# A change to a kernel

A Trainium2 kernel in raw Bass for eight cores. Each change is traced through the code before it is run; then its result is given, and at the end why.

## The inputs

From the reference program:

~~~python
D_MODEL = 1024
BATCH = 8
SEQ = 2048
DEPTH = 1
EPS = 1e-6
MLA_HEADS = 8
MLA_NOPE = 64
MLA_ROPE = 32
MLA_VDIM = 64
MLA_Q_RANK = 384
MLA_KV_RANK = 256
MLA_QK = MLA_NOPE + MLA_ROPE
MLA_WIDTH = MLA_HEADS * MLA_VDIM
ROPE_THETA = 10000.0
Q_BLOCK = 128
GLA_HEADS = 4
GLA_DK = D_MODEL // 2
GLA_DV = D_MODEL
GLA_HK = GLA_DK // GLA_HEADS
GLA_HV = GLA_DV // GLA_HEADS
GLA_GATE_RANK = 16
GLA_GATE_NORM = 16.0
GLA_CHUNK = 64
SPLITS = (MLA_Q_RANK, MLA_KV_RANK, MLA_ROPE, MLA_WIDTH,
          GLA_DK, GLA_DK, GLA_DV, GLA_GATE_RANK, GLA_DV,
          D_MODEL, D_MODEL)
D_IN = sum(SPLITS)
def setup_inputs(seed: int = 0) -> dict:
    key = jax.random.key(seed)
    ks = jax.random.split(key, 20)
    def w(k, shape, fan_in):
        return jax.random.normal(k, shape, jnp.float32) * fan_in ** -0.5
    def gain(k, shape):
        return 1.0 + 0.02 * jax.random.normal(k, shape, jnp.float32)
    x = jax.random.normal(ks[0], (BATCH, SEQ, D_MODEL), jnp.float32)
    positions = (jnp.arange(SEQ, dtype=jnp.int32)[None, :]
                 + jax.random.randint(ks[1], (BATCH, 1), 0, 64, dtype=jnp.int32))
    return {
        'x': x,
        'positions': positions,
        'g_in': gain(ks[2], (DEPTH, D_MODEL)),
        'w_in': w(ks[3], (DEPTH, D_MODEL, D_IN), D_MODEL),
        'g_q': gain(ks[4], (DEPTH, MLA_Q_RANK)),
        'w_uq': w(ks[5], (DEPTH, MLA_Q_RANK, MLA_HEADS * MLA_QK), MLA_Q_RANK),
        'g_kv': gain(ks[6], (DEPTH, MLA_KV_RANK)),
        'w_ukv': w(ks[7], (DEPTH, MLA_KV_RANK, MLA_HEADS * (MLA_NOPE + MLA_VDIM)), MLA_KV_RANK),
        'w_gla_gate': w(ks[8], (DEPTH, GLA_GATE_RANK, GLA_DK), GLA_GATE_RANK),
        'b_gla_gate': 0.01 * jax.random.normal(ks[9], (DEPTH, GLA_DK), jnp.float32),
        'g_gla': gain(ks[10], (DEPTH, GLA_HV)),
        'w_proj_mla': w(ks[11], (DEPTH, MLA_WIDTH, D_MODEL), MLA_WIDTH),
        'w_proj_gla': w(ks[12], (DEPTH, GLA_DV, D_MODEL), GLA_DV),
        'w_out': w(ks[13], (DEPTH, D_MODEL, D_MODEL), D_MODEL),
        'g_final': gain(ks[14], (D_MODEL,)),
    }
~~~

## The kernel

This version passes the check below. Parts that the changes do not touch are left out, as marked.

~~~python
import math
import numpy as np
import concourse.bass as bass
import concourse.mybir as mybir
from concourse.bass_utils import run_bass_kernel_spmd
F32 = mybir.dt.float32
BF16 = mybir.dt.bfloat16
I32 = mybir.dt.int32
AF = mybir.ActivationFunctionType
ALU = mybir.AluOpType
DSZ = {F32: 4, BF16: 2, I32: 4}
S = 2048
D = 1024
NT = 16
NC4 = 4
EPS = 1e-6
DIN = 6320
C_CQ, C_CKV, C_KR, C_ZM, C_QG, C_KG, C_VG, C_ALR, C_ZG, C_GM, C_GG = (
    0, 384, 640, 672, 1184, 1696, 2208, 3232, 3248, 4272, 5296)
NXB = 4
NPT = 3
UNITS = 40
SCALE = 96.0 ** -0.5
TWO_PI = 2 * math.pi
C1 = 6.28125
C2 = TWO_PI - C1
class Arena:
    def __init__(self, nc, nbytes):
        self.t = nc.alloc_sbuf_tensor("arena", [128, nbytes // 4], F32)
        self.nbytes = nbytes
        self.top = 0
        self.views = {F32: self.t}
    def at(self, off, dtype, n):
        sz = DSZ[dtype]
        assert off % 4 == 0 and off + n * sz <= self.nbytes, ("SBUF arena overflow", off, n * sz, self.nbytes)
        if dtype not in self.views:
            self.views[dtype] = self.t.bitcast(dtype)
        return self.views[dtype][:, off // sz: off // sz + n]
    def tile(self, dtype, n, align=64):
        off = (self.top + align - 1) // align * align
        self.top = off + n * DSZ[dtype]
        return self.at(off, dtype, n)
class Banks:
    def __init__(self, nc):
        self.full = [nc.alloc_semaphore(f"bank{b}_full") for b in range(8)]
        self.drained = [nc.alloc_semaphore(f"bank{b}_drained") for b in range(8)]
        self.n_full = [0] * 8
        self.n_drained = [0] * 8
        self.of = {}
    def take(self, key, b, drains=1, fills=1):
        before = self.n_drained[b]
        self.n_full[b] += fills
        self.n_drained[b] += drains
        self.of[key] = (b, self.n_full[b], before, self.n_drained[b])
class Engine:
    def __init__(self, e):
        self.e = e
        self.seen = {}
    def wait_ge(self, sem, value):
        if value > self.seen.get(sem.name, 0):
            self.seen[sem.name] = value
            self.e.wait_ge(sem, value)
BLOCKS = ("qg", "kg", "vg0", "vg1", "zg0", "zg1", "zm", "wpm", "gm0", "gm1", "pg0", "gg0", "pg1", "gg1", "wo0", "wo1")
def r3(ap, a):
    return ap.rearrange("p (a b) -> p a b", a=a)
def k3(dram2d):
    return dram2d.rearrange("(kc p) n -> p kc n", p=128)
PIECES = {"lat": 8, "sm": 8, "X1": 3, "X2": 3, "q": 3, "k": 2, "v": 4, "qg": 8, "kg": 8}
def group(key):
    n = PIECES[key[0]]
    return [("F", key, k) for k in range(n)]
def order_front():
    def lat(c, j, k0, k1):
        return group(("lat", c, j))[k0:k1]
    def tensor(s):
        c, i = s // 4 - 1, s % 4
        if c < 0:
            return {1: [("rtr", 0, 0), ("rtr", 0, 1)], 2: [("rtr", 1, 0), ("rtr", 1, 1), ("rtr", 2, 0), ("rtr", 2, 1)],
                    3: [("rtr", 3, 0), ("rtr", 3, 1)]}.get(s, [])
        if c > 3:
            return [("ones", 3, 3), ("ones", 3, 4)] + group(("v", 0, 1))
        if i == 0:
            return group(("sm", c)) + ([("ones", c - 1, 3), ("ones", c - 1, 4)] if c else []) + lat(c, 0, 0, 4)
        first = {9: ("q", 0, 0), 10: ("X1", 0), 11: ("X2", 0), 13: ("k", 0, 0), 14: ("v", 0, 0), 15: ("X1", 1),
                 17: ("q", 0, 1), 18: ("X2", 1), 19: ("k", 0, 1)}
        mine = group(first[s]) if s in first else []
        if i == 1:
            return lat(c, 0, 4, 8) + lat(c, 1, 0, 4) + mine + lat(c, 1, 4, 8)
        if i == 2:
            return lat(c, 2, 0, 6) + mine + [("ones", c, 0)] + lat(c, 2, 6, 8) + lat(c, 3, 0, 4) + [("ones", c, 1)]
        return lat(c, 3, 4, 8) + mine + [("ones", c, 2)] + lat(c, 4, 0, 8)
    def scalar(s):
        c, i = s // 4 - 1, s % 4
        out = {9: [("ev", ("q", 0, 0))], 15: [("ev", ("v", 0, 0))], 17: [("ev", ("q", 0, 1))], 20: [("ev", ("v", 0, 1))]}.get(s, [])
        if i == 0:
            return ([("sq", c - 1, 3), ("sq", c - 1, 4)] if c > 0 else []) + ([("norm", 3, 4)] if c > 3 else []) + out
        if i == 1:
            return ([("norm", c - 1, 4)] if c > 0 else []) + ([("sq", c, 0)] if c >= 0 else []) + out
        if c < 0:
            return out
        if i == 2:
            return [("alr", c), ("sq", c, 1)] + out
        return [("sq", c, 2)] + out + [("norm", c, 2)]
    def vector(s):
        c, i = s // 4 - 1, s % 4
        out = {10: [("ropeA", 0)], 11: [("ropeB", 0)], 12: [("ropeC", 0)], 14: [("ev", ("k", 0, 0))], 15: [("ropeA", 1)],
               18: [("ropeB", 1)], 19: [("ropeC", 1)], 20: [("ev", ("k", 0, 1))]}.get(s, [])
        if i == 0:
            return ([("nlat", c - 1, 2)] if c > 0 else []) + out + ([("nlat", 3, 4)] if c > 3 else [])
        if i == 1:
            return ([("kr", c)] if c >= 0 else []) + ([("nlat", c - 1, 4)] if c > 0 else []) + out
        if c < 0:
            return out
        return ([("krope", c)] if i == 2 else []) + out
    out = [("xs", 0), ("xn", 0), ("xs", 1), ("xn", 1), ("xt", 0), ("sin", 0), ("xs", 2)]
    for s in range(NT + 5):
        pe = tensor(s)
        if s + 1 < NT:
            pe = pe[0:6] + [("xt", s + 1)] + pe[6:]
        x2 = [("xn", s + 2)] if s + 2 < NT else []
        x3 = [("xs", s + 3)] if s + 3 < NT else []
        act = ([("xc", s)] if s < NT else []) + ([("sin", 1)] if s == 0 else [])
        if s >= 4 and s % 4 == 3:
            act += scalar(s)[:-1] + x3 + scalar(s)[-1:]
        else:
            act += scalar(s) + x3
        dve = vector(s)
        out += pe + act + dve[0:1] + x2 + dve[1:]
        if s < 4:
            out += [("rtc",) + g[1:] for g in pe if g[0] == "rtr"]
    return out
def attention_units():
    return [(p, c, hh, k) for p in range(4) for c in range(NC4) for hh in range(2) for k in range(2 * c + 2)]
N_QKG = (5, 7, 8, 12)
def order_attention():
    units = attention_units()
    qkg = [(w, l, c) for c in range(NC4) for l in range(4) for w in ("qg", "kg")]
    out = []
    fill, done, cost, total = [], 0, 0.0, 1.0
    def weight(u):
        p, c, hh, k = units[u]
        return 0.6 + 0.6 if k == 2 * c + 1 else 1.0
    ends = [v for v, (p, c, hh, k) in enumerate(units) if k == 2 * c + 1]
    for u in range(len(units) + 5):
# ... lines 145 to 172 left out
def order_gates():
    chains = [(c, l) for c in range(NC4) for l in range(4)]
    out = []
    for i in range(2 * NT):
        out.append(("vg", i // 2, i % 2))
        if i % 2 == 0:
            j = i // 2
            out += [("gate",) + chains[j], ("gexp",) + chains[j], ("gln",) + chains[j], ("scan",) + chains[j]]
            if j > 0:
                out += [("gexps",) + chains[j - 1], ("gmul",) + chains[j - 1]]
    out += [("gexps",) + chains[-1], ("gmul",) + chains[-1]]
    return out
# ... lines 185 to 205 left out
def order_merge():
    return [(which, m, c) for which in ("ym", "yg") for m in range(8) for c in range(NC4)]
def build_program():
    nc = bass.Bass("TRN2", target_bir_lowering=False)
    def din(name, shape, dt=F32):
        return nc.dram_tensor(name, shape, dt, kind="ExternalInput").ap()
# ... lines 212 to 226 left out
    out_d = nc.dram_tensor("out", [S, D], F32, kind="ExternalOutput").ap()
    A = Arena(nc, 212736)
    psum = nc.alloc_psum_tensor("psum", [128, 4096], F32)
    psum_b = psum.bitcast(BF16)
    B = Banks(nc)
    def bank(i):
        return psum[:, i * 512:(i + 1) * 512]
    def bank2(i):
        return r3(psum[:, i * 512:(i + 2) * 512], 2)
    def bank_b(i):
        return psum_b[:, i * 1024:(i + 1) * 1024]
    hT = r3(A.tile(BF16, 8 * S), 8)
    slots = [A.tile(BF16, 4096) for _ in range(4)]
    off_oT = (A.top + 63) // 64 * 64
    oT = r3(A.tile(BF16, 4 * S), 4)
    junk = A.tile(BF16, D)
    ident_b = A.tile(BF16, 128)
    ident_f = A.tile(F32, 128)
    ones_b = A.tile(BF16, 128)
    maskb = A.tile(BF16, 128)
    mask01 = A.tile(BF16, 128)
    eps_t = A.tile(F32, 1)
    half_t = A.tile(F32, 1)
    mhalf = A.tile(F32, 2)
    lnq_t = A.tile(F32, 1)
    sign_t = A.tile(F32, 1)
    gq_t = A.tile(F32, 3)
    gkv_t = A.tile(F32, 2)
    ggl_t = A.tile(F32, 2)
    nbg_t = A.tile(F32, 4)
    dec = r3(A.tile(F32, 4 * NT), 4)
    posi = A.tile(I32, NT)
    posf = A.tile(F32, NT)
    freqrow = A.tile(F32, 16)
    st0 = A.tile(F32, 3 * NT)
    ss4 = [A.tile(F32, 6) for _ in range(2)]
# ... lines 263 to 265 left out
    o_cq, o_ckv, o_QR, o_wuq, o_wukv, o_qg, o_kg, o_end = 55296, 67584, 75776, 83968, 88576, 92672, 109056, 125440
    assert base + o_end <= A.nbytes, (base + o_end, A.nbytes)
    def at(off, dtype, n):
        return A.at(base + off, dtype, n)
# ... lines 270 to 272 left out
    V = [r3(at(o_V + 6144 * i, BF16, NT * 192), NT) for i in range(2)]
    PT = [r3(at(o_PT + 2048 * i, BF16, 1024), 2) for i in range(NPT)]
# ... lines 275 to 278 left out
    QR = [at(o_QR + 4096 * i, BF16, S) for i in range(2)]
    wuq = r3(at(o_wuq, BF16, 3 * 768), 3)
    wukv = r3(at(o_wukv, BF16, 2 * 1024), 2)
    qgT = r3(at(o_qg, BF16, 4 * S), 4)
    kgT = r3(at(o_kg, BF16, 4 * S), 4)
    cosT = A.at(off_oT, F32, S)
    sinT = A.at(off_oT + 8192, F32, S)
    rep = [at(o_Q + 8192, F32, S), at(o_K + 8192, F32, S)]
    ang = [at(o_QR + 2048 * i, F32, 512) for i in range(4)]
    ang_i = [at(o_QR + 2048 * i, I32, 512) for i in range(4)]
    sq = [at(o_V + 6144 + 1024 * i, BF16, 512) for i in range(4)]
    rtmp = [at(o_V + 10240 + 2048 * i, F32, 512) for i in range(4)]
    krope = at(o_rc, BF16, S)
    krt = [slots[i].bitcast(F32)[:, 1536:2048] for i in range(2)]
    xs = [at(o_qg + 4096 * i, F32, D) for i in range(NXB)]
    xn = [at(o_kg + 2048 * i, BF16, D) for i in range(2)]
    gin_bc = at(o_kg + 4096, F32, D)
    ropet = [at(o_kg + 8192 + 2048 * i, F32, 512) for i in range(4)]
    gA = [at(o_K + 2048 * i, F32, 512) for i in range(2)]
    gB = [at(o_K + 4096 + 2048 * i, F32, 512) for i in range(2)]
    gC = [at(o_K + 8192 + 2048 * i, F32, 512) for i in range(2)]
    rmask = at(o_K + 12288, F32, 512)
    kstt = [r3(at(o_K + 14336 + 512 * i, BF16, 256), 2) for i in range(2)]
    junk2 = [at(o_K + 15360 + 512 * i, BF16, 256) for i in range(2)]
    zu = [at(o_K + 1024 * i, BF16, 512) for i in range(3)]
    vg = r3(at(o_cq, BF16, NT * 1024), NT)
    Sbf = [[r3(at(o_wukv + 2048 * p + 1024 * i, BF16, 512), 2) for i in range(2)] for p in range(2)]
    zgT = r3(at(0, BF16, 8 * S), 8)
    Sst = [r3(at(32768 + 2048 * p, F32, 512), 2) for p in range(2)]
    AmT = [r3(at(36864 + 512 * i, BF16, 256), 2) for i in range(2)]
    kstT = [r3(at(37888 + 512 * i, BF16, 256), 2) for i in range(2)]
# ... lines 310 to 316 left out
    gfin_bc = at(o_cq + 24576, F32, D)
    slots.append(at(o_cq + 28672, BF16, 4096))
    fst = st0
    UN = attention_units()
    FRONT, ATTN, GATES, GLA, MERGE = order_front(), order_attention(), order_gates(), order_gla(), order_merge()
    NU = len(UN)
    ENDS = [u for u, (p, c, hh, k) in enumerate(UN) if k == 2 * c + 1]
    def unit_n0(u):
        p, c, hh, k = UN[u]
        return 256 if k == 2 * c + 1 else 0
    def block_of(u):
        p, c, hh, k = UN[u]
        return (p * NC4 + c) * 2 + hh
    def block_ends(u):
        p, c, hh, k = UN[u]
        return k == 2 * c + 1
    n_misc = 0
    IN_FRONT = [st[1] for st in FRONT if st[0] == "F" and st[2] == 0]
    for st in FRONT + ATTN:
        if st[0] == "xt":
            B.take(st, 2)
        elif st[0] == "rtr":
            B.take(st, n_misc % 2)
            n_misc += 1
        elif st[0] == "ones" and st[2] in (0, 3):
            B.take(("norm",) + (st[1], (2, 4)[st[2] // 3]), 0)
        elif st[0] == "F" and st[2] == 0:
            if st[1][0] == "lat":
                B.take(st[1], 3 + st[1][2])
            elif st[1][0] == "sm":
                B.take(st[1], 1, drains=2)
            elif st[1] in IN_FRONT:
                B.take(st[1], 0 if st[1] in (("q", 0, 0), ("q", 0, 1), ("k", 0, 0)) else 1)
            else:
                B.take(st[1], n_misc % 2)
                n_misc += 1
        elif st[0] == "S":
            B.take(st, 2 + 2 * (st[1] % 2))
        elif st[0] == "PV" and block_ends(st[1]):
            n = block_of(st[1])
            B.take(("O", n), 6 + n % 2, fills=0)
    evac = {}
    for st in GATES:
# ... lines 360 to 365 left out
    for st in GLA:
        if st[0] in ("zg", "zm"):
# ... lines 368 to 379 left out
    for n, st in enumerate(MERGE):
# ... lines 381 to 385 left out
    sem = nc.alloc_semaphore
# ... lines 387 to 391 left out
    W = {}
    def load(name, slot, after, kcn=8):
        n_loads[slot] += 1
        i = BLOCKS.index(name)
        W[name] = (slot, n_loads[slot], r3(slots[slot], kcn), slots[slot], wblk_d[i * 128:(i + 1) * 128, :], after)
    load("qg", 2, None)
    load("kg", 3, None)
    load("vg0", 0, ("lat", 3, 2))
    load("vg1", 1, ("sm", 3))
    load("zg0", 2, ("qg", 3, 3))
    load("zg1", 3, ("kg", 3, 3))
    load("zm", 0, ("vg", NT - 1, 0))
    load("wpm", 1, ("vg", NT - 1, 1), 4)
    load("gm0", 2, ("zg", 3, 3))
    load("gm1", 3, ("zg", 7, 3))
    load("pg0", 4, None)
    load("gg0", 0, ("zm", 3, 3))
    load("pg1", 1, ("y", "ym", 7, 3))
    load("gg1", 2, ("g", "ym", 3, 3))
    wcq = [r3(slots[0][:, 1024 * j:1024 * (j + 1)], 8) for j in range(3)]
    wckv = r3(slots[1][:, 0:2048], 8)
    wsm = r3(slots[1][:, 2048:3072], 8)
    g_const, v_const, g_vones, g_gcon = sem("g_const"), sem("v_const"), sem("g_vones"), sem("g_gcon")
    d_xs = [sem(f"d_xs{i}") for i in range(NXB)]
    d_gin, d_pos, d_small = sem("d_gin"), sem("d_pos"), sem("d_small")
    a_xss, g_xms, g_xrs, v_xn = sem("a_xss"), sem("g_xms"), sem("g_xrs"), sem("v_xn")
    v_ang, a_sin = sem("v_ang"), sem("a_sin")
    a_sq, p_ones, a_lln, a_lrs = sem("a_sq"), sem("p_ones"), sem("a_lln"), sem("a_lrs")
    v_w = sem("v_w")
    v_kr1, v_kr, v_qr = sem("v_kr1"), sem("v_kr"), sem("v_qr")
    d_k0 = [sem(f"d_k0_{c}") for c in range(NC4)]
    d_q0 = [sem(f"d_q0_{c}") for c in range(NC4)]
    d_k1 = sem("d_k1")
    d_q = [None] + [sem(f"d_q{p}") for p in range(1, 4)]
    p_pv, a_rln, a_rc = sem("p_pv"), sem("a_rln"), sem("a_rc")
    d_wga, d_gla = sem("d_wga"), sem("d_gla")
    a_gexp, a_gln, v_scan, a_dec, a_gB, a_gC = (
        sem("a_gexp"), sem("a_gln"), sem("v_scan"), sem("a_dec"), sem("a_gB"), sem("a_gC"))
    v_qmul, v_kmul = sem("v_qmul"), sem("v_kmul")
    v_kst, a_sbf, a_oss, g_oms, g_ors = sem("v_kst"), sem("a_sbf"), sem("a_oss"), sem("g_oms"), sem("g_ors")
    v_zm, g_wg, v_yu, v_mT = sem("v_zm"), sem("g_wg"), sem("v_yu"), sem("v_mT")
    d_gfin = sem("d_gfin")
    d_wout = [sem("d_wout0"), sem("d_wout1")]
    d_xf = [sem(f"d_xf{i}") for i in range(NXB)]
    a_fss, a_fln, a_frs, v_oo = sem("a_fss"), sem("a_fln"), sem("a_frs"), sem("v_oo")
    d_out = [sem("d_out0"), sem("d_out1")]
    def full(key):
        b, n, _, _ = B.of[key]
        return B.full[b], n
    def drained(key):
        b, _, _, after = B.of[key]
        return B.drained[b], after
    def read_once(key):
        b, _, before, _ = B.of[key]
        return B.drained[b], before + 1
    LAST_O = [("O", 30), ("O", 31)]
    LAST_OT = ("ot", 2 * NT - 1)
    def sp_program(engine):
        e = Engine(engine)
        def load_x(t):
            engine.dma_start(out=xs[t % NXB], in_=x_d[t * 128:(t + 1) * 128, :]).then_inc(d_xs[t % NXB], 16)
        engine.dma_start(out=posi, in_=pos_d).then_inc(d_pos, 16)
        load_x(0)
        engine.dma_start(out=gin_bc, in_=gin_d.to_broadcast([128, D])).then_inc(d_gin, 16)
        for t in range(1, NXB):
            load_x(t)
        engine.dma_start(out=gq_t, in_=gq_d).then_inc(d_small, 16)
        engine.dma_start(out=gkv_t, in_=gkv_d).then_inc(d_small, 16)
        for t in range(NXB, NT):
            e.wait_ge(v_xn, t - NXB + 1)
            load_x(t)
        for c in range(NC4):
            sl = slice(c * 512, (c + 1) * 512)
            e.wait_ge(v_kr, c + 1)
            for hf in range(2):
                engine.dma_start(out=Kall[64 + 16 * hf:80 + 16 * hf, 0:2, sl], in_=krope[32 * hf:32 * hf + 16, sl].unsqueeze(1).to_broadcast([16, 2, 512])).then_inc(d_k0[c], 16)
            if c < 2:
                e.wait_ge(v_qr, 2 * c + 2)
                for h in range(2):
                    for hf in range(2):
                        engine.dma_start(out=Qall[64 + 16 * hf:80 + 16 * hf, h, sl], in_=QR[hf][16 * h:16 * h + 16, sl]).then_inc(d_q0[c], 16)
        e.wait_ge(*full(("rtr", 3, 0)))
        e.wait_ge(*full(("rtr", 3, 1)))
        for hf in range(2):
            engine.dma_start(out=Kall[64 + 16 * hf:80 + 16 * hf, 2:4, :], in_=krope[32 * hf:32 * hf + 16, :].unsqueeze(1).to_broadcast([16, 2, S])).then_inc(d_k1, 16)
        for c in range(2, NC4):
# ... lines 478 to 483 left out
        engine.dma_start(out=wga[16:32, :], in_=wgg_d).then_inc(d_wga, 16)
        engine.dma_start(out=nbg_t, in_=bgg_d).then_inc(d_gla, 16)
        engine.dma_start(out=ggl_t, in_=ggla_d).then_inc(d_gla, 16)
# ... lines 487 to 493 left out
        engine.dma_start(out=gfin_bc, in_=gfin_d.to_broadcast([128, D])).then_inc(d_gfin, 16)
        for t in range(NXB):
            engine.dma_start(out=xf[t], in_=x_d[t * 128:(t + 1) * 128, :]).then_inc(d_xf[t], 16)
        for t in range(NT):
# ... lines 498 to 505 left out
            if u < NT:
                engine.dma_start(out=xf[u % NXB], in_=x_d[u * 128:(u + 1) * 128, :]).then_inc(d_xf[u % NXB], 16)
        for k in range(2):
            e.wait_ge(d_out[k], 16 * (NT // 2 + k))
    def pool_program(engine):
        e = Engine(engine)
        TT = engine.tensor_tensor
        def load_slot(name):
            slot, _, _, dst, src, after = W[name]
            if after is not None:
                e.wait_ge(*full(after))
            engine.dma_start(out=dst, in_=src).then_inc(d_slot[slot], 16)
        engine.iota(iota_i, [[1, 128]], base=0, channel_multiplier=-1).then_inc(g_const, 1)
# ... lines 519 to 523 left out
        engine.memset(mhalf, -0.5).then_inc(g_const, 1)
        engine.memset(lnq_t, math.log(128.0 ** -0.5)).then_inc(g_const, 1)
        engine.memset(sign_t, 1.0).then_inc(g_const, 1)
        e.wait_ge(g_const, 22)
        engine.memset(sign_t[0:16, :], -1.0).then_inc(g_const, 1)
        engine.memset(V[0][:, :, 64:128], 1.0).then_inc(g_vones, 1)
        for st in FRONT:
            if st == ("xs", 2):
                engine.dma_start(out=slots[1][:, 2048:3072], in_=wsm_d).then_inc(d_sm, 16)
                for j in range(3):
                    engine.dma_start(out=slots[0][:, 1024 * j:1024 * (j + 1)], in_=wcq_d[:, 1024 * j:1024 * (j + 1)]).then_inc(d_cq[j], 16)
                engine.dma_start(out=slots[1][:, 0:2048], in_=wckv_d).then_inc(d_ckv, 16)
            elif st == ("xs", 6):
                engine.dma_start(out=wuq, in_=r3(wuq_d, 3)).then_inc(d_wuq, 16)
                engine.dma_start(out=wukv, in_=r3(wukv_d, 2)).then_inc(d_wukv, 16)
            elif st == ("xs", 14):
                load_slot("qg")
                load_slot("kg")
            if st[0] == "xs":
                t = st[1]
                ss, ms, rs = (st0[:, 3 * t + k:3 * t + k + 1] for k in range(3))
                e.wait_ge(a_xss, t + 1)
                engine.tensor_scalar(out=ms, in0=ss, scalar1=1.0 / D, scalar2=EPS, op0=ALU.mult, op1=ALU.add).then_inc(g_xms, 1)
                e.wait_ge(g_xms, t + 1)
                TT(out=rs, in0=ms, in1=mhalf[:, 0:1], op=ALU.pow).then_inc(g_xrs, 1)
        e.wait_ge(v_kr, 4)
        e.wait_ge(*full(("norm", 3, 4)))
        for j in range(5):
            e.wait_ge(*drained(("lat", 3, j)))
        engine.memset(V[1][:, :, 64:128], 1.0).then_inc(g_vones, 1)
        load_slot("vg0")
        load_slot("vg1")
        e.wait_ge(*full(("rtr", 3, 0)))
        e.wait_ge(*full(("rtr", 3, 1)))
        e.wait_ge(g_vones, 2)
        engine.memset(wga, 0.0).then_inc(g_gcon, 1)
        e.wait_ge(g_gcon, 1)
        e.wait_ge(d_gla, 32)
        engine.tensor_scalar(out=nbg_t, in0=nbg_t, scalar1=-1.0, scalar2=None, op0=ALU.mult).then_inc(g_gcon, 1)
        load_slot("zg0")
        load_slot("zg1")
        e.wait_ge(p_pv, NU)
        engine.memset(rmask, 1.0).then_inc(g_gcon, 1)
# ... lines 567 to 582 left out
        def gains(name):
            slot, n, w = W[name][0:3]
            e.wait_ge(d_slot[slot], 16 * n)
            for par in range(2):
                half = w.rearrange("p (k two) n -> p k two n", two=2)[:, :, par, :]
                engine.tensor_scalar(out=half, in0=half, scalar1=ggl_t[:, par:par + 1], scalar2=None, op0=ALU.mult).then_inc(g_wg, 1)
        gains("pg0")
        e.wait_ge(v_zm, 16)
        for hf in range(2):
            i = BLOCKS.index(("wo0", "wo1")[hf])
            engine.dma_start(out=woutb[:, hf, :], in_=wblk_d[i * 128:(i + 1) * 128, :]).then_inc(d_wout[hf], 16)
        load_slot("gg1")
        load_slot("pg1")
        gains("pg1")
    def pe_program(engine):
        e = Engine(engine)
        def bank_free(key):
            b, _, before, _ = B.of[key]
            e.wait_ge(B.drained[b], before)
            return b
        def evacuated(key):
            e.wait_ge(*drained(key))
        def weights(name):
            slot, n, w = W[name][0:3]
            e.wait_ge(d_slot[slot], 16 * n)
            return w
        def last_of(key, mm):
            mm.then_inc(full(key)[0], 1)
        def hT_ready(c):
            for t in range(4 * c, 4 * c + 4):
                evacuated(("xt", t))
        def piece(key, k):
            kind = key[0]
            if kind in ("lat", "sm"):
                c = key[1]
                sl = slice(c * 512, (c + 1) * 512)
                if kind == "sm":
                    e.wait_ge(d_sm, 16)
                    w = wsm[:, k, :]
                elif key[2] < 3:
                    e.wait_ge(d_cq[key[2]], 16)
                    w = wcq[key[2]][:, k, :]
                else:
                    e.wait_ge(d_ckv, 16)
                    w = wckv[:, k, (key[2] - 3) * 128:(key[2] - 2) * 128]
                hT_ready(c)
                b = bank_free(key)
                mm = engine.matmul(bank(b), lhsT=w, rhs=hT[:, k, sl], start=(k == 0), stop=(k == 7))
            elif kind in ("X1", "X2"):
                c = key[1]
                c0 = 512 if kind == "X1" else 640
                e.wait_ge(v_w, 3)
                for j in range(3):
                    evacuated(("lat", c, j))
                b = bank_free(key)
                mm = engine.matmul(bank(b), lhsT=wuq[:, k, c0:c0 + 128], rhs=cqT[:, k, c * 512:(c + 1) * 512], start=(k == 0), stop=(k == 2))
            elif kind == "q":
                _, p, c = key
                e.wait_ge(v_w, 3)
                for j in range(3):
                    evacuated(("lat", c, j))
                b = bank_free(key)
                mm = engine.matmul(bank(b), lhsT=wuq[:, k, p * 128:(p + 1) * 128], rhs=cqT[:, k, c * 512:(c + 1) * 512], start=(k == 0), stop=(k == 2))
            elif kind == "k":
                _, p, c = key
                e.wait_ge(v_w, 5)
                for j in range(3, 5):
                    evacuated(("lat", c, j))
                b = bank_free(key)
                mm = engine.matmul(bank(b), lhsT=wukv[:, k, p * 128:(p + 1) * 128], rhs=ckvT[:, k, c * 512:(c + 1) * 512], start=(k == 0), stop=(k == 1))
            elif kind == "v":
                _, p, c = key
                e.wait_ge(v_w, 5)
                for j in range(3, 5):
                    evacuated(("lat", c, j))
                b = bank_free(key)
                t = 4 * c + k
                for kc in range(2):
                    mm = engine.matmul(bank(b)[:, k * 128:(k + 1) * 128], lhsT=ckvT[:, kc, t * 128:(t + 1) * 128],
                                       rhs=wukv[:, kc, 512 + p * 128:640 + p * 128], start=(kc == 0), stop=(kc == 1))
            else:
                _, l, c = key
                w = weights(kind)
                b = bank_free(key)
                mm = engine.matmul(bank(b), lhsT=w[:, k, l * 128:(l + 1) * 128], rhs=hT[:, k, c * 512:(c + 1) * 512], start=(k == 0), stop=(k == 7))
            if k == PIECES[kind] - 1:
                last_of(key, mm)
        n_ones = 0
        for st in FRONT:
            if st[0] == "rtr":
                _, g, idx = st
                e.wait_ge(v_const, 2)
                e.wait_ge(a_sin, 2 * (g // 2) + idx + 1)
                b = bank_free(st)
                for k in range(4):
                    t = 4 * g + k
                    mm = engine.transpose(out=bank(b)[:, k * 128:(k + 1) * 128], in_=rep[idx][:, t * 128:(t + 1) * 128], identity=ident_f)
                last_of(st, mm)
            elif st[0] == "xt":
                t = st[1]
                e.wait_ge(v_xn, t + 1)
                b = bank_free(st)
                for kc in range(8):
                    mm = engine.transpose(out=bank_b(b)[:, kc * 128:(kc + 1) * 128], in_=xn[t % 2][:, kc * 128:(kc + 1) * 128], identity=ident_b)
                last_of(st, mm)
            elif st[0] == "F":
                piece(st[1], st[2])
            elif st[0] == "ones":
                _, c, j = st
                fin = ("norm", c, 2 if j < 3 else 4)
                b = B.of[fin][0]
                e.wait_ge(g_const, 23)
                e.wait_ge(a_sq, 5 * c + j + 1)
                if j in (0, 3):
                    bank_free(fin)
                mm = engine.matmul(bank(b), lhsT=ones_b, rhs=sq[n_ones % 4], start=(j in (0, 3)), stop=(j in (2, 4)))
                n_ones += 1
                mm.then_inc(B.full[b] if j in (2, 4) else p_ones, 1)
        for st in ATTN:
# ... lines 702 to 745 left out
        for st in GATES:
# ... lines 747 to 759 left out
        for st in GLA:
# ... lines 761 to 813 left out
        for st in MERGE:
# ... lines 815 to 843 left out
    def act_program(engine):
        e = Engine(engine)
        def filled(key):
            e.wait_ge(*full(key))
            return B.of[key][0]
        def evacuated(key):
            e.wait_ge(*drained(key))
        e.wait_ge(v_const, 4)
        e.wait_ge(g_const, 23)
        n_sq = 0
        for st in FRONT:
            if st[0] == "xs":
                t = st[1]
                e.wait_ge(d_xs[t % NXB], 16 * (t // NXB + 1))
                e.wait_ge(a_xss, t)
                engine.activation(out=junk, in_=xs[t % NXB], func=AF.Square, accum_out=st0[:, 3 * t:3 * t + 1]).then_inc(a_xss, 1)
            elif st[0] == "sin":
                e.wait_ge(v_ang, 11)
                half = st[1]
                for idx in range(2):
                    src = r3(ang[1][:, idx * 256 + half * 128:idx * 256 + half * 128 + 128], 8).unsqueeze(2).to_broadcast([128, 8, 8, 16])
                    dst = rep[idx][:, half * 1024:(half + 1) * 1024].rearrange("p (t h f) -> p t h f", t=8, h=8)
                    engine.activation(out=dst, in_=src, func=AF.Sin).then_inc(a_sin, 1)
            elif st[0] == "xc":
                t = st[1]
                b = filled(("xt", t))
                engine.activation(out=hT[:, :, t * 128:(t + 1) * 128], in_=r3(bank_b(b), 8), func=AF.Copy).then_inc(B.drained[b], 1)
            elif st[0] == "sq":
                _, c, j = st
                b = filled(("lat", c, j))
                if n_sq >= 4:
                    cc, jj = divmod(n_sq - 4, 5)
                    if jj in (2, 4):
                        e.wait_ge(*full(("norm", cc, jj)))
                    else:
                        e.wait_ge(p_ones, 3 * cc + (0, 1, 1, 2, 2)[jj] + 1)
                engine.activation(out=sq[n_sq % 4], in_=bank(b), func=AF.Square).then_inc(a_sq, 1)
                n_sq += 1
            elif st[0] == "norm":
                _, c, j = st
                b = filled(st)
                i = 0 if j == 2 else 2
                engine.activation(out=rtmp[i], in_=bank(b), func=AF.Ln, scale=1.0 / (384.0 if j == 2 else 256.0), bias=eps_t).then_inc(B.drained[b], 1)
                evacuated(st)
                if c > 0:
                    for jj in range(3) if j == 2 else range(3, 5):
                        evacuated(("lat", c - 1, jj))
                engine.activation(out=rtmp[i + 1], in_=rtmp[i], func=AF.Exp, scale=-0.5).then_inc(a_lrs, 1)
            elif st[0] == "alr":
                c = st[1]
                b = filled(("sm", c))
                e.wait_ge(*read_once(("sm", c)))
                engine.activation(out=alr[:, c * 512:(c + 1) * 512], in_=bank(b)[0:32, :], func=AF.Copy).then_inc(B.drained[b], 1)
            elif st[0] == "ev" and st[1][0] == "q":
                _, p, c = st[1]
# ... lines 899 to 903 left out
            elif st[0] == "ev" and st[1][0] == "v":
# ... lines 905 to 907 left out
                dst = V[0][:, 4 * c:4 * c + 4, :].rearrange("p t (s e) -> p t s e", s=3)[:, :, 0:3:2, :]
                engine.activation(out=dst, in_=bank(b).rearrange("p (t s e) -> p t s e", t=4, s=2), func=AF.Copy).then_inc(B.drained[b], 1)
        for st in ATTN:
            if st[0] == "S":
# ... lines 912 to 916 left out
                elif u == 0:
                    for j in range(5):
                        evacuated(("lat", 3, j))
                engine.activation(out=PT[u % NPT][:, :, n0:512], in_=bank2(b)[:, :, n0:512], func=AF.Exp, scale=SCALE).then_inc(B.drained[b], 1)
            elif st[0] == "rcp":
                n_o = st[1]
# ... lines 923 to 932 left out
                e.wait_ge(p_pv, u + 1)
                engine.activation(out=rc[k][slo:slo + 64, :], in_=bank(b)[slo:slo + 64, :], func=AF.Ln).then_inc(a_rln, 1)
                e.wait_ge(a_rln, n_o + 1)
                engine.activation(out=rc[k][slo:slo + 64, :], in_=rc[k][slo:slo + 64, :], func=AF.Exp, scale=-1.0).then_inc(a_rc, 1)
        e.wait_ge(p_pv, NU)
        e.wait_ge(g_gcon, 2)
        for st in GATES:
            if st[0] == "vg" and evac[st] == "act":
                _, t, hp = st
                b = filled(st)
                engine.activation(out=vg[:, t, hp * 512:(hp + 1) * 512], in_=bank(b), func=AF.Copy).then_inc(B.drained[b], 1)
            elif st[0] == "gexp":
                _, c, l = st
                j = 4 * c + l
                b = filled(("gate", c, l))
                if j >= 2:
                    e.wait_ge(a_gC, j - 1)
                engine.activation(out=gA[j % 2], in_=bank(b), func=AF.Exp, scale=-1.0, bias=nbg_t[:, l:l + 1]).then_inc(B.drained[b], 1)
            elif st[0] == "gln":
                _, c, l = st
                j = 4 * c + l
                evacuated(("gate", c, l))
                if j >= 2:
                    e.wait_ge(v_qmul, j - 1)
                engine.activation(out=gB[j % 2], in_=gA[j % 2], func=AF.Ln, bias=1.0, scale=1.0).then_inc(a_gln, 1)
            elif st[0] == "gexps":
                _, c, l = st
                j = 4 * c + l
                e.wait_ge(v_scan, j + 1)
                engine.activation(out=dec[:, l, 4 * c:4 * c + 4], in_=r3(gA[j % 2], 4)[:, :, 127], func=AF.Exp, scale=-1.0 / 16).then_inc(a_dec, 1)
                engine.activation(out=gB[j % 2], in_=gA[j % 2], func=AF.Exp, scale=-1.0 / 16, bias=lnq_t).then_inc(a_gB, 1)
                if j >= 2:
                    e.wait_ge(v_kmul, j - 1)
                engine.activation(out=gC[j % 2], in_=gA[j % 2], func=AF.Exp, scale=1.0 / 16).then_inc(a_gC, 1)
        n_zm = 0
        for st in GLA:
            if st[0] == "zg":
                _, m, c = st
                b = filled(st)
                engine.activation(out=zgT[:, m, c * 512:(c + 1) * 512], in_=bank(b), func=AF.Silu).then_inc(B.drained[b], 1)
            elif st[0] == "zm":
                b = filled(st)
                if n_zm >= 3:
                    e.wait_ge(v_zm, n_zm - 2)
                engine.activation(out=zu[n_zm % 3], in_=bank(b), func=AF.Silu).then_inc(B.drained[b], 1)
                n_zm += 1
            elif st[0] == "st0":
                u = st[1]
                if u // 2 < NT - 1:
                    b = filled(("kt", u))
                    if u >= 2:
                        filled(("ps", u - 2))
                    engine.activation(out=kstt[u % 2], in_=r3(bank_b(b)[:, 0:256], 2), func=AF.Copy).then_inc(B.drained[b], 1)
            elif st[0] == "st1":
                u = st[1]
                t, p = divmod(u, 2)
                if t < NT - 1:
                    evacuated(("ps", u))
                    if t >= 1:
                        filled(("o", u - 2))
                    engine.activation(out=Sbf[p][(t + 1) % 2].rearrange("p l v -> p (l v)"), in_=Sst[p].rearrange("p l v -> p (l v)"), func=AF.Copy).then_inc(a_sbf, 1)
                b = filled(("o", u))
                if u >= 2:
                    evacuated(("o", u - 2))
                for l in range(2):
                    if u >= 1:
                        e.wait_ge(a_oss, 2 * (u - 1) + l + 1)
                    engine.activation(out=junk2[l], in_=bank(b)[:, l * 256:(l + 1) * 256], func=AF.Square, accum_out=ss4[u % 2][:, l:l + 1]).then_inc(a_oss, 1)
        evacuated(LAST_OT)
        for n, st in enumerate(MERGE):
            b = filled(("g",) + st)
            engine.activation(out=yt[n % 2], in_=bank(b), func=AF.Tanh, scale=0.5).then_inc(B.drained[b], 1)
        for t in range(NT):
            ss, ln, rs = (fst[:, 3 * t + k:3 * t + k + 1] for k in range(3))
            evacuated(("f", t, 0))
            eps = eps_t
            if t == NT - 1:
                engine.activation(out=junk[:, 0:512], in_=xf[t % NXB][:, 0:512], func=AF.Square, accum_out=ss).then_inc(a_fss, 1)
                e.wait_ge(a_fss, t + 1)
                eps = half_t
                engine.activation(out=eps, in_=ss, func=AF.Identity, scale=1.0 / D, bias=eps_t).then_inc(a_fln, 1)
                evacuated(("f", t, 1))
                e.wait_ge(a_fln, t + 1)
                engine.activation(out=junk[:, 512:1024], in_=xf[t % NXB][:, 512:1024], func=AF.Square, accum_out=ss).then_inc(a_fss, 1)
            else:
                evacuated(("f", t, 1))
                engine.activation(out=junk, in_=xf[t % NXB], func=AF.Square, accum_out=ss).then_inc(a_fss, 1)
            last = t // (NT - 1)
            e.wait_ge(a_fss, t + 1 + last)
            engine.activation(out=ln, in_=ss, func=AF.Ln, scale=1.0 / D, bias=eps).then_inc(a_fln, 1)
            e.wait_ge(a_fln, t + 1 + last)
            engine.activation(out=rs, in_=ln, func=AF.Exp, scale=-0.5).then_inc(a_frs, 1)
    def dve_program(engine):
        e = Engine(engine)
        def filled(key):
            e.wait_ge(*full(key))
            return B.of[key][0]
        def evacuated(key):
            e.wait_ge(*drained(key))
        TT, TS, STT, CP = engine.tensor_tensor, engine.tensor_scalar, engine.scalar_tensor_tensor, engine.tensor_copy
        e.wait_ge(g_const, 1)
        TS(out=ident_f, in0=iota_i, scalar1=0, scalar2=None, op0=ALU.is_equal).then_inc(v_const, 1)
        e.wait_ge(v_const, 1)
        CP(out=ident_b, in_=ident_f).then_inc(v_const, 1)
        TS(out=maskb, in0=iota_i, scalar1=0, scalar2=-30000.0, op0=ALU.is_lt, op1=ALU.mult).then_inc(v_const, 1)
        TS(out=mask01, in0=iota_i, scalar1=0, scalar2=None, op0=ALU.is_ge).then_inc(v_const, 1)
# ... lines 1039 to 1049 left out
        e.wait_ge(v_ang, 5)
        STT(out=ang[1], in0=ang[3], scalar=-C1, in1=ang[0], op0=ALU.mult, op1=ALU.add).then_inc(v_ang, 1)
        e.wait_ge(v_ang, 6)
        STT(out=ang[0], in0=ang[3], scalar=-C2, in1=ang[1], op0=ALU.mult, op1=ALU.add).then_inc(v_ang, 1)
        e.wait_ge(v_ang, 7)
        TS(out=ang[2], in0=ang[0], scalar1=math.pi, scalar2=-TWO_PI, op0=ALU.is_gt, op1=ALU.mult)
# ... lines 1056 to 1062 left out
        def rope_first(c):
            sl = slice(c * 512, (c + 1) * 512)
            for idx in range(2):
                evacuated(("rtr", c, idx))
            if c > 0:
                e.wait_ge(v_qr, 2 * c)
            b = filled(("X1", c))
            TT(out=ropet[0], in0=bank(b), in1=cosT[:, sl], op=ALU.mult)
            TT(out=ropet[3], in0=bank(b), in1=sinT[:, sl], op=ALU.mult).then_inc(B.drained[b], 1)
        def rope_second(c):
            sl = slice(c * 512, (c + 1) * 512)
            b = filled(("X2", c))
            TT(out=ropet[1], in0=bank(b), in1=sinT[:, sl], op=ALU.mult)
            TT(out=ropet[2], in0=bank(b), in1=cosT[:, sl], op=ALU.mult).then_inc(B.drained[b], 1)
        def rope_sums(c):
            sl = slice(c * 512, (c + 1) * 512)
            evacuated(("X1", c))
            evacuated(("X2", c))
            TT(out=QR[0][:, sl], in0=ropet[0], in1=ropet[1], op=ALU.subtract).then_inc(v_qr, 1)
            TT(out=QR[1][:, sl], in0=ropet[2], in1=ropet[3], op=ALU.add).then_inc(v_qr, 1)
        def piece_done(key):
# ... lines 1084 to 1098 left out
            elif kind == "v":
# ... lines 1100 to 1105 left out
                CP(out=dst, in_=bank(b).rearrange("p (t s e) -> p t s e", t=4, s=2)).then_inc(B.drained[b], 1)
            elif kind in ("qg", "kg"):
                _, l, c = key
                b = filled(key)
                dst = qgT if kind == "qg" else kgT
                CP(out=dst[:, l, c * 512:(c + 1) * 512], in_=bank(b)).then_inc(B.drained[b], 1)
        for st in FRONT:
            if st[0] == "rtc":
                _, g, idx = st
                b = filled(("rtr", g, idx))
                CP(out=(sinT, cosT)[idx][:, g * 512:(g + 1) * 512], in_=bank(b)).then_inc(B.drained[b], 1)
            elif st[0] == "xn":
                t = st[1]
                rs = st0[:, 3 * t + 2:3 * t + 3]
                e.wait_ge(d_gin, 16)
                e.wait_ge(g_xrs, t + 1)
                if t >= 2:
                    filled(("xt", t - 2))
                STT(out=xn[t % 2], in0=xs[t % NXB], scalar=rs, in1=gin_bc, op0=ALU.mult, op1=ALU.mult).then_inc(v_xn, 1)
            elif st[0] == "nlat":
                _, c, j = st
                e.wait_ge(a_lrs, 2 * c + (1 if j == 2 else 2))
                for jj in range(3) if j == 2 else range(3, 5):
                    dst = (cqT[:, jj, :] if jj < 3 else ckvT[:, jj - 3, :])[:, c * 512:(c + 1) * 512]
                    b = filled(("lat", c, jj))
                    TT(out=dst, in0=bank(b), in1=rtmp[1 if j == 2 else 3], op=ALU.mult).then_inc(B.drained[b], 1)
                if (c, j) == (0, 2):
                    e.wait_ge(d_small, 32)
                    e.wait_ge(d_wuq, 16)
                    for k in range(3):
                        TS(out=wuq[:, k, :], in0=wuq[:, k, :], scalar1=gq_t[:, k:k + 1], scalar2=None, op0=ALU.mult).then_inc(v_w, 1)
                    e.wait_ge(d_wukv, 16)
                    for k in range(2):
                        TS(out=wukv[:, k, :], in0=wukv[:, k, :], scalar1=gkv_t[:, k:k + 1], scalar2=None, op0=ALU.mult).then_inc(v_w, 1)
# ... lines 1140 to 1149 left out
            elif st[0] == "krope":
                c = st[1]
                e.wait_ge(v_kr1, c + 1)
                e.wait_ge(*read_once(("sm", c)))
                STT(out=krope[0:48, c * 512:(c + 1) * 512], in0=krt[1][0:48, :], scalar=sign_t[0:48, :], in1=krt[0][0:48, :], op0=ALU.mult, op1=ALU.add).then_inc(v_kr, 1)
            elif st[0] == "ropeA":
                rope_first(st[1])
# ... lines 1157 to 1162 left out
        for st in ATTN:
# ... lines 1164 to 1173 left out
        for st in GATES:
# ... lines 1175 to 1194 left out
        for st in GLA:
# ... lines 1196 to 1238 left out
            elif st[0] == "st2b":
# ... lines 1240 to 1245 left out
                zsl = zgT[:, 4 * p:4 * p + 4, tb]
                TT(out=zsl, in0=r3(bank_b(b)[:, 0:512], 4), in1=zsl, op=ALU.mult).then_inc(B.drained[b], 1)
        for n, st in enumerate(MERGE):
            which, m, c = st
# ... lines 1250 to 1252 left out
            if which == "ym":
                STT(out=mT[:, m, sl], in0=yt[n % 2], scalar=1.0, in1=bank(b), op0=ALU.add, op1=ALU.mult).then_inc(B.drained[b], 1)
            else:
                STT(out=yu[n % 2], in0=yt[n % 2], scalar=1.0, in1=bank(b), op0=ALU.add, op1=ALU.mult).then_inc(B.drained[b], 1)
                evacuated(("y",) + st)
                evacuated(("y", "ym", m, c))
                TT(out=mT[:, m, sl], in0=mT[:, m, sl], in1=yu[n % 2], op=ALU.add).then_inc(v_mT, 1)
        e.wait_ge(d_gfin, 16)
        for t in range(NT + 1):
            if t < NT:
                e.wait_ge(d_xf[t % NXB], 16 * (t // NXB + 1))
                for hf in range(2):
                    b = filled(("f", t, hf))
                    xh = xf[t % NXB][:, hf * 512:(hf + 1) * 512]
                    STT(out=xh, in0=bank(b), scalar=0.5, in1=xh, op0=ALU.mult, op1=ALU.add).then_inc(B.drained[b], 1)
            if t >= 1:
                u = t - 1
# ... lines 1270 to 1272 left out
                for cols in ([slice(0, D)] if u < NT - 1 else [slice(0, 512), slice(512, D)]):
                    STT(out=oout[u % 2][:, cols], in0=xf[u % NXB][:, cols], scalar=fst[:, 3 * u + 2:3 * u + 3], in1=gfin_bc[:, cols], op0=ALU.mult, op1=ALU.mult).then_inc(v_oo, 1)
    with nc.Block() as block:
        block.tensor(pe_program)
# ... lines 1277 to 1281 left out
_NC_CACHE = {}
# ... lines 1283 to 1298 left out
    def rows(w):
        k, n = w.shape
        return np.ascontiguousarray(w.reshape(k // 128, 128, n).transpose(1, 0, 2).reshape(128, k // 128 * n))
# ... lines 1302 to 1329 left out
~~~

## The check

Each version is built for the chip and then run in the instruction-level simulator with its race detector on. The run must end, and the outputs must be finite and agree with the reference within bounds. A version can fail by a data race, a semaphore race, a deadlock, NaN or inf, wrong values, a read of memory that it has not written, or a refusal by the build. The simulator fills memory that was never written with NaN and refuses most reads of bytes that still belong to an earlier tile.

## Change 1, to the kernel above

~~~diff
--- before.py
+++ after.py
@@ -112,21 +112,18 @@
         if c < 0:
             return out
         return ([("krope", c)] if i == 2 else []) + out
-    out = [("xs", 0), ("xn", 0), ("xs", 1), ("xn", 1), ("xt", 0), ("sin", 0), ("xs", 2)]
-    for s in range(NT + 5):
-        pe = tensor(s)
-        if s + 1 < NT:
-            pe = pe[0:6] + [("xt", s + 1)] + pe[6:]
+    out = [("xs", 0), ("xn", 0), ("xs", 1), ("xn", 1), ("sin", 0), ("xs", 2)]
+    for s in range(NT + 4):
+        pe = tensor(s + 1)
         x2 = [("xn", s + 2)] if s + 2 < NT else []
         x3 = [("xs", s + 3)] if s + 3 < NT else []
-        act = ([("xc", s)] if s < NT else []) + ([("sin", 1)] if s == 0 else [])
-        if s >= 4 and s % 4 == 3:
-            act += scalar(s)[:-1] + x3 + scalar(s)[-1:]
+        act, dve = scalar(s + 1), vector(s + 1)
+        if act and act[-1][0] == "norm" and act[-1][2] == 2:
+            act = act[:-1] + x3 + act[-1:]
         else:
-            act += scalar(s) + x3
-        dve = vector(s)
+            act = ([("sin", 1)] if s == 0 else []) + act + x3
         out += pe + act + dve[0:1] + x2 + dve[1:]
-        if s < 4:
+        if s < 3:
             out += [("rtc",) + g[1:] for g in pe if g[0] == "rtr"]
     return out
 def attention_units():
@@ -291,7 +288,7 @@
     krope = at(o_rc, BF16, S)
     krt = [slots[i].bitcast(F32)[:, 1536:2048] for i in range(2)]
     xs = [at(o_qg + 4096 * i, F32, D) for i in range(NXB)]
-    xn = [at(o_kg + 2048 * i, BF16, D) for i in range(2)]
+    xn = [slots[2][:, D * i:D * (i + 1)] for i in range(NXB)]
     gin_bc = at(o_kg + 4096, F32, D)
     ropet = [at(o_kg + 8192 + 2048 * i, F32, 512) for i in range(4)]
     gA = [at(o_K + 2048 * i, F32, 512) for i in range(2)]
@@ -333,9 +330,7 @@
     n_misc = 0
     IN_FRONT = [st[1] for st in FRONT if st[0] == "F" and st[2] == 0]
     for st in FRONT + ATTN:
-        if st[0] == "xt":
-            B.take(st, 2)
-        elif st[0] == "rtr":
+        if st[0] == "rtr":
             B.take(st, n_misc % 2)
             n_misc += 1
         elif st[0] == "ones" and st[2] in (0, 3):
@@ -414,6 +409,7 @@
     g_const, v_const, g_vones, g_gcon = sem("g_const"), sem("v_const"), sem("g_vones"), sem("g_gcon")
     d_xs = [sem(f"d_xs{i}") for i in range(NXB)]
     d_gin, d_pos, d_small = sem("d_gin"), sem("d_pos"), sem("d_small")
+    d_hT = [sem(f"d_hT{i}") for i in range(NXB)]
     a_xss, g_xms, g_xrs, v_xn = sem("a_xss"), sem("g_xms"), sem("g_xrs"), sem("v_xn")
     v_ang, a_sin = sem("v_ang"), sem("a_sin")
     a_sq, p_ones, a_lln, a_lrs = sem("a_sq"), sem("p_ones"), sem("a_lln"), sem("a_lrs")
@@ -457,9 +453,11 @@
             load_x(t)
         engine.dma_start(out=gq_t, in_=gq_d).then_inc(d_small, 16)
         engine.dma_start(out=gkv_t, in_=gkv_d).then_inc(d_small, 16)
-        for t in range(NXB, NT):
-            e.wait_ge(v_xn, t - NXB + 1)
-            load_x(t)
+        for t in range(NT):
+            e.wait_ge(v_xn, t + 1)
+            engine.dma_start(out=hT[:, :, t * 128:(t + 1) * 128], in_=xn[t % NXB], transpose=True).then_inc(d_hT[t % NXB], 16)
+            if t + NXB < NT:
+                load_x(t + NXB)
         for c in range(NC4):
             sl = slice(c * 512, (c + 1) * 512)
             e.wait_ge(v_kr, c + 1)
@@ -536,9 +534,6 @@
             elif st == ("xs", 6):
                 engine.dma_start(out=wuq, in_=r3(wuq_d, 3)).then_inc(d_wuq, 16)
                 engine.dma_start(out=wukv, in_=r3(wukv_d, 2)).then_inc(d_wukv, 16)
-            elif st == ("xs", 14):
-                load_slot("qg")
-                load_slot("kg")
             if st[0] == "xs":
                 t = st[1]
                 ss, ms, rs = (st0[:, 3 * t + k:3 * t + k + 1] for k in range(3))
@@ -546,6 +541,10 @@
                 engine.tensor_scalar(out=ms, in0=ss, scalar1=1.0 / D, scalar2=EPS, op0=ALU.mult, op1=ALU.add).then_inc(g_xms, 1)
                 e.wait_ge(g_xms, t + 1)
                 TT(out=rs, in0=ms, in1=mhalf[:, 0:1], op=ALU.pow).then_inc(g_xrs, 1)
+        load_slot("kg")
+        for i in range(NXB):
+            e.wait_ge(d_hT[i], 16 * (NT // NXB))
+        load_slot("qg")
         e.wait_ge(v_kr, 4)
         e.wait_ge(*full(("norm", 3, 4)))
         for j in range(5):
@@ -609,8 +608,8 @@
         def last_of(key, mm):
             mm.then_inc(full(key)[0], 1)
         def hT_ready(c):
-            for t in range(4 * c, 4 * c + 4):
-                evacuated(("xt", t))
+            for i in range(NXB):
+                e.wait_ge(d_hT[i], 16 * (c + 1))
         def piece(key, k):
             kind = key[0]
             if kind in ("lat", "sm"):
@@ -677,13 +676,6 @@
                 for k in range(4):
                     t = 4 * g + k
                     mm = engine.transpose(out=bank(b)[:, k * 128:(k + 1) * 128], in_=rep[idx][:, t * 128:(t + 1) * 128], identity=ident_f)
-                last_of(st, mm)
-            elif st[0] == "xt":
-                t = st[1]
-                e.wait_ge(v_xn, t + 1)
-                b = bank_free(st)
-                for kc in range(8):
-                    mm = engine.transpose(out=bank_b(b)[:, kc * 128:(kc + 1) * 128], in_=xn[t % 2][:, kc * 128:(kc + 1) * 128], identity=ident_b)
                 last_of(st, mm)
             elif st[0] == "F":
                 piece(st[1], st[2])
@@ -864,10 +856,6 @@
                     src = r3(ang[1][:, idx * 256 + half * 128:idx * 256 + half * 128 + 128], 8).unsqueeze(2).to_broadcast([128, 8, 8, 16])
                     dst = rep[idx][:, half * 1024:(half + 1) * 1024].rearrange("p (t h f) -> p t h f", t=8, h=8)
                     engine.activation(out=dst, in_=src, func=AF.Sin).then_inc(a_sin, 1)
-            elif st[0] == "xc":
-                t = st[1]
-                b = filled(("xt", t))
-                engine.activation(out=hT[:, :, t * 128:(t + 1) * 128], in_=r3(bank_b(b), 8), func=AF.Copy).then_inc(B.drained[b], 1)
             elif st[0] == "sq":
                 _, c, j = st
                 b = filled(("lat", c, j))
@@ -1119,8 +1107,8 @@
                 rs = st0[:, 3 * t + 2:3 * t + 3]
                 e.wait_ge(d_gin, 16)
                 e.wait_ge(g_xrs, t + 1)
-                if t >= 2:
-                    filled(("xt", t - 2))
+                if t >= NXB:
+                    e.wait_ge(d_hT[t % NXB], 16 * (t // NXB))
                 STT(out=xn[t % 2], in0=xs[t % NXB], scalar=rs, in1=gin_bc, op0=ALU.mult, op1=ALU.mult).then_inc(v_xn, 1)
             elif st[0] == "nlat":
                 _, c, j = st
~~~

### Trace

1. The diff, in order.
   - `order_front`: `xt` and `xc` leave; the loop becomes `range(NT + 4)` and uses `tensor(s + 1)`, `scalar(s + 1)`, `vector(s + 1)`; `rtc` now follows for `s < 3`.
   - `xn`: from two buffers at `o_kg` to `NXB` = 4 views of `slots[2]`, 1024 bf16 each.
   - Banks: `xt` no longer takes bank 2.
   - Semaphores: new `d_hT[0..3]`.
   - `sp_program`: 16 transposing DMAs `xn[t % NXB]` to `hT`, interleaved with `load_x`.
   - `pool_program`: the loads of `qg` and `kg` move after the FRONT loop; `qg` waits on `d_hT`.
   - `hT_ready`: waits on `d_hT` in place of bank 2's drains.
   - PE `xt` and ACT `xc` branches removed.
   - DVE `xn`: the guard becomes `if t >= NXB: e.wait_ge(d_hT[t % NXB], 16 * (t // NXB))`; the STT below it is a context line.

2. The front order. Does dropping slot 0 lose any step? `tensor(0)` has c = -1 and its dictionary has keys 1, 2, 3 only; `scalar(0)` and `vector(0)` are empty as well. The trips s = 0..19 now give arguments 1..20, where the old loop gave 0..20. `rtr` is issued for arguments 1..3, which are s = 0..2, so `s < 3` covers every `rtc`. The test `act[-1][2] == 2` picks the trips with i = 3 and c >= 0, the same ones that `s >= 4 and s % 4 == 3` picked. Nothing is lost.

3. Can the new order deadlock? The group `lat(0)` begins in trip s = 3 and needs token tiles 0..3. `("xn", 3)` is in trip s = 1, so DVE reaches it before any `nlat`. At the last chunk, trip s = 15 (argument 16) needs tiles 12..15, and `("xn", 15)` stands in trip 13. SP at t waits for `v_xn` at t + 1, transposes, then reloads `xs[t % 4]` with tile t + 4. DVE at t = 4 waits for `d_hT[0]` at 16, which the transpose of tile 0 supplies, already issuable after `v_xn` = 1. These waits form no cycle.

4. The semaphore counts of `d_hT`. Each of the four is raised by 16 for t = i, i + 4, i + 8 and i + 12, so it ends at 64. `hT_ready(0)` waits for 16 on all four and `hT_ready(3)` for 64; the Pool wait is `16 * (NT // NXB)` = 64. Can two DMAs on one semaphore be in flight together? Tile 4's transpose waits for `v_xn` at 5, and DVE's step 4 waited for `d_hT[0]` at 16 first. Tile 0's sixteen increments are therefore in before tile 4's start, and no mixed count can satisfy a wait.

5. The transpose operands. Source: 128 partitions of 1024 bf16 in SBUF. Destination: `hT[:, :, t*128:(t+1)*128]`, shape [128, 8, 128] in SBUF, with 256-byte innermost runs. The Trainium skill's DMA page asks for HWDGE, a 2-byte dtype, an SBUF destination, partitions in multiples of 16 and 32-byte alignment; the SP queue, bf16 and the 64-byte-aligned tiles meet these. The page also warns that two transposing streams in flight corrupt each other. All printed transposes are on SP, so there is one stream.

6. The `xs` reuse. `load_x(t + 4)` overwrites `xs[t % 4]` after `v_xn` reaches t + 1. The STT of tile t read it, and that STT waited for `g_xrs`, which follows `a_xss`, so ACT's Square has finished too. That reuse is ordered.

7. The new home of `xn`. `slots[2]` is 4096 bf16, exactly 4 × 1024. The old first filler of `slots[2]` was `load_slot("qg")` at `xs` 14; it now waits for 64 on each `d_hT`, after the last transpose has read. `load_slot("kg")` writes `slots[3]`, which `xn` does not touch; `krt` sits in slots 0 and 1. The move is sound as far as bytes and later loads go.

8. Who writes each `xn` buffer, under which index? The SP line reads `in_=xn[t % NXB]`. The DVE line is `STT(out=xn[t % 2], in0=xs[t % NXB], ...)`. By hand:
   - t = 0: STT writes `xn[0]`; the DMA reads `xn[0]`.
   - t = 1: STT writes `xn[1]`; the DMA reads `xn[1]`.
   - t = 2: STT writes `xn[0]`; the DMA reads `xn[2]`.
   - t = 3: STT writes `xn[1]`; the DMA reads `xn[3]`.
   - t = 15: STT writes `xn[1]`; the DMA reads `xn[3]`.

   The writer uses modulus 2 and the reader modulus 4. No printed line writes `xn[2]` or `xn[3]` before those DMAs.

9. Is the write at t = 2 into `xn[0]` ordered after tile 0's DMA has read it? The old guard, `filled(("xt", t - 2))` from t = 2 on, is removed. The new guard applies only for `t >= NXB`, so t = 2 waits only for `d_gin` and `g_xrs` at 3. `g_xrs` follows from `g_xms`, `a_xss` and `d_xs[2]`; that load of `xs[2]` was issued before tile 0's transpose and says nothing about it. Nothing passes tile 0's `d_hT[0]` back to DVE. The DMA's read of `xn[0]`, which waits only for `v_xn` at 1, and the STT's write of the same bytes are unordered. Tile 3 against tile 1 on `xn[1]` is the same.

10. Do later trips close it? At t = 4 DVE waits for `d_hT[0]` at 16 before writing `xn[0]`. At t = 6 it writes `xn[0]` again after waiting for `d_hT[2]` at 16, which is tile 2's DMA. Tile 4's DMA also reads `xn[0]`, and its count on `d_hT[0]` is 32, which t = 6 does not await. The conflict recurs in each group of four.

11. What follows in the data? Tile 2's transpose reads `xn[2]`, which was never written and so holds NaN. It starts only after `v_xn` = 3, that is, after the racing STT of step 9. If execution goes past the race, an unwritten read comes next.

12. The remaining places. Removing `xt` from bank 2 leaves `S` to count from its own start; `take` derives both counts, so they agree. In the passing code bank 2 needed `xt` drains, and no printed reader names `xt` now.

13. Weighing. The ordering, counts, operands and slot reuse close. The index left at `t % 2` gives two faults. The unordered overwrite of `xn[0]` at t = 2 exists on every schedule and stands before the read of unwritten `xn[2]`, whose DMA needs that very STT's increment. A data race is the likeliest first report; the unwritten read is the alternative if the detector does not stop at the write.

Verdict before the run: it fails with a data race (chance of passing: 2 in 100).

### Result

The version failed with a data race.

~~~text
RaceCondition: Single-core race (core 0)
WRITE(arena) without proper synchronization with prior op READ(arena) that updates d_hT0 to 16, but this WRITE only waited on d_hT0 >= 0. The prior op is SDMA packets on HWDGE queue of SP (qSPDynamicHW) engines 0,1,2,3,4,5,6,7,8,9,10,11,12,13,14,15 (#8 on engine 0).
Prior Instruction I-8175 :  SP DmaTransposeAnt out=[dt.bfloat16@arena_set:[[106368, 128], [2048, 8], [1, 128]]] in=[dt.bfloat16@arena_set+24576:[[106368, 128], [1, 1024]]] tile_src_rows=16 tile_src_cols=128  update:S[d_hT0]+=16
Current Instruction I-6398 : DVE TensorScalarPtr out=[dt.bfloat16@arena_set+24576:[[106368, 128], [1, 1024]]] in=[dt.float32@arena_set+46928:[[53184, 128], [1, 1024]], dt.float32@arena_set+21640:[[53184, 128], [1, 1]], dt.float32@arena_set+50000:[[53184, 128], [1, 1024]]] op0=AluOpType.mult reverse0=False op1=AluOpType.mult reverse1=False apply_transpose=False is_tensor_scalar_addr=False is_scalar_tensor_tensor=True is_tensor_tensor_scan=False negate_second_output=False  update:S[v_xn]++1
~~~

## Trying a fix

Steps 8 and 9 found this. The READ is SP's transpose of tile 0 from `xn[0]`, at bf16 offset 24576, the start of `slots[2]`; the WRITE is DVE's STT at t = 2, with `d_hT0 >= 0`. The writer needs modulus `NXB`, matching its guard and the DMA.

~~~diff
--- before.py
+++ after.py
@@ -1110,5 +1110,5 @@
                 if t >= NXB:
                     e.wait_ge(d_hT[t % NXB], 16 * (t // NXB))
-                STT(out=xn[t % 2], in0=xs[t % NXB], scalar=rs, in1=gin_bc, op0=ALU.mult, op1=ALU.mult).then_inc(v_xn, 1)
+                STT(out=xn[t % NXB], in0=xs[t % NXB], scalar=rs, in1=gin_bc, op0=ALU.mult, op1=ALU.mult).then_inc(v_xn, 1)
             elif st[0] == "nlat":
                 _, c, j = st
~~~

Tile t now writes the buffer its transpose reads. Its previous reader is tile t - 4, whose full count `16 * (t // NXB)` on `d_hT[t % NXB]` the guard awaits, so the race and the unwritten reads both go. No wait, count or byte is added. The remaining risks are the element order of the transpose into the three-dimensional `hT` slice, and a left-out line that uses `slots[2]` early. Both look small. Chance of passing: 88 in 100.

The patched version passed the check.

The pass confirms that the index was the only fault that this check finds, and that the transpose's element order in `hT` agrees with the reference; the patched version was not run on a chip. The patch cures the fault: each tile's DMA reads the buffer that its STT filled. It adds no wait and gives up nothing of the change, the four buffers now being used in full. The printed code shows no other place to mend.

## Why change 1 failed

The deciding rule is that an engine may overwrite the source of a DMA only when its write is ordered after that DMA's read, as it is behind the full count of that DMA's completion semaphore, by its own wait or through a chain of waits. The Trainium skill's DMA page says that the full count is what shows that a DMA is done.

In the passing kernel two buffers stood with `filled(("xt", t - 2))`, so the PE transposes of tile t - 2 were done before the write. The change replaced that guard by one for a ring of four but left the STT's index at `t % 2`, so the new guard does not await the last reader of the buffer that is written.

A chip would be harmed too: tile 0's DMA may read tile 2's rows, and without any race tile 2's DMA reads `xn[2]`, which no printed line filled with that tile.

The trace in hindsight. Step 8 decided it by setting modulus 2 against modulus 4; step 9 gave the pair that the message reports. The order in step 13 holds: tile 2's DMA waits for `v_xn` at 3, which that STT supplies. The unwritten read of steps 8 and 11 was not reported for the failing version; the patched version does not have it, since its STT fills `xn[2]` and `xn[3]`. Its pass agrees with steps 3 to 7 for the checker only. Step 5's single stream covers printed lines only, because part of `sp_program` is left out, and step 12 likewise speaks only of printed readers.

To carry over. When a change deepens a buffer ring, compare the modulus of the writer, the reader and the reuse guard, context lines included, and run the trips before the guard first applies.
